# A change to a kernel

A Trainium2 kernel in raw Bass. Each change is traced through the code before it is run; then its result is given, and at the end why.

## The inputs

From the reference program:

~~~python
D_MODEL = 1024
BATCH = 1
SEQ = 512
DEPTH = 2
CTX_LEN = 256
GRID_W = 64
N_MIXERS = 2
N_HEADS = 8
HEAD_DIM = 64
V_DIM = 2 * HEAD_DIM
QK_WIDTH = N_HEADS * 2 * HEAD_DIM
V_WIDTH = N_HEADS * V_DIM
ROPE_THETA = 10000.0
ROPE_PAIRS = HEAD_DIM // 4
N_FOURIER_GROUPS = 4
FOURIER_GROUP = D_MODEL // N_FOURIER_GROUPS
D_FF = 2816
N_MOD = 9
Q_BLOCK = 128
EPS = 1e-6
N_ATTN_LAYERS = (DEPTH + N_MIXERS - 1) // N_MIXERS
N_FOURIER_LAYERS = DEPTH // N_MIXERS
DEPTH_2 = 1
NSA_HEADS = 8
NSA_KV_HEADS = 2
NSA_GROUP = NSA_HEADS // NSA_KV_HEADS
SWA_HEADS = 8
SWA_KV_HEADS = 2
SWA_GROUP = SWA_HEADS // SWA_KV_HEADS
NSA_WIDTH = NSA_HEADS * HEAD_DIM
SWA_WIDTH = SWA_HEADS * HEAD_DIM
NSA_KV_WIDTH = NSA_KV_HEADS * HEAD_DIM
SWA_KV_WIDTH = SWA_KV_HEADS * HEAD_DIM
CMP_LEN = 32
CMP_STRIDE = 16
CMP_HIDDEN = 256
SLC_LEN = 64
SLC_TOPK = 8
NSA_WINDOW = 256
SLC_QUERY_CHUNK = 64
SWA_WINDOW = 128
BAND_BLOCK = 128
N_GROUPS = 4
EXPERTS_PER_GROUP = 8
EXPERT_TOPK = 2
EXPERT_FF = 256
def setup_inputs(seed=0):
    out = dict(first_inputs(seed))
    for name, value in second_inputs(seed + 1).items():
        if name != "x":
            out[name + "_2"] = value
    return out
def setup_inputs(seed=0):
    import zlib
    import numpy as np
    out = dict(_drawn_inputs(seed))
    spreads = {}
    factors = {'attn_q_g': 4.855,
     'attn_k_g': 4.042,
     'attn_lam_q1': 3.201,
     'attn_lam_k1': 3.914,
     'attn_lam_q2': 3.43,
     'attn_lam_k2': 5.482,
     'norm_mix_g_2': 4.053,
     'cmp_pos_k_2': 6.729,
     'b_group_2': 27.456,
     'b_expert_2': 20.81,
     'norm_final_g_2': 8.048,
     'cmp_pos_v_2': 5.382,
     'sinks_2': 8.0,
     'norm_ffn_g_2': 5.878}
    for name, (base, spread) in spreads.items():
        noise = np.random.default_rng([zlib.crc32(name.encode()), seed]).standard_normal(out[name].shape)
        drawn = base * np.exp(spread * noise) if base else spread * noise
        out[name] = jnp.asarray(drawn.astype(out[name].dtype))
    for name, factor in factors.items():
        out[name] = (out[name] * factor).astype(out[name].dtype)
    return out
~~~

## The kernel

This version passes the check below. Parts that the changes do not touch are left out, as marked.

~~~python
from collections import namedtuple
from contextlib import ExitStack
import numpy as np
import concourse.bass as bass
from concourse import mybir
F32 = mybir.dt.float32
F32R = mybir.dt.float32r
ALU = mybir.AluOpType
ACT = mybir.ActivationFunctionType
AX_X = mybir.AxisListType.X
ds = bass.ds
P = 128
D = 1024
# ... lines 14 to 16 left out
NT = NX + NY
# ... lines 18 to 27 left out
MOE_BLOCKS = EXPERTS + EXTRAS
PAIRS = MOE_BLOCKS // 2
# ... lines 30 to 40 left out
        self.sem = ctx.enter_context(nc.semaphore(name))
        self.at = 0
# ... lines 43 to 65 left out
def build(nc, io, ctx):
    def sb(name, shape, at=ctx, dtype=F32):
# ... lines 68 to 100 left out
    slot_rows = ctx.enter_context(nc.sbuf_tensor("slot_rows", [P, 2, PAIRS], mybir.dt.uint32))
# ... lines 102 to 110 left out
    def placed(name, at, shape, dtype=F32):
# ... lines 112 to 126 left out
    def xin(n):
        return work[:, 8 * D:9 * D] if n % 2 == 0 else tmp[:].rearrange("p a n -> p (a n)")[:, 0:D]
    hbuf = h = big = work = rope = mod_w = cond_row = None
    def stage_buffers(tag, which=("big", "work"), own=None):
        nonlocal hbuf, h, big, work, rope, mod_w, cond_row
# ... lines 132 to 135 left out
        if "work" not in which:
# ... lines 137 to 139 left out
        work = sb("work" + tag, [P, 12 * NT], own)
        mod_w = [work[:, b * 3 * D:(b + 1) * 3 * D].rearrange("p (a k) -> p a k", a=3) for b in range(2)]
        cond_row = work[:, 6 * D:8 * D].rearrange("p (c k) -> p c k", c=2)
# ... lines 143 to 150 left out
    turn_ev = [count(f"turned_copied{s}") for s in range(1)]
# ... lines 152 to 157 left out
    dve_chain = count("vector_step")
# ... lines 159 to 183 left out
    hidden_mm = count("expert_gate_and_up_products")
# ... lines 185 to 267 left out
    def step(ins):
        ins.then_inc(dve_chain.sem, 1)
        dve_chain.at += 1
    def steps_done(eng):
        eng.wait_ge(dve_chain.sem, dve_chain.at)
# ... lines 273 to 301 left out
        at = ds(tile, n)
# ... lines 303 to 323 left out
    def opening(nxt, scratch, homes, w_high, h_high, h_low, gain, shift):
# ... lines 325 to 342 left out
        opened = {"pe": turn_done + proj_done + slab_done,
                  "vector": hidden_low + act_done + added + mod_used + [mod_summed],
                  "scalar": raw_done + exp_done + turn_ev}
# ... lines 346 to 481 left out
        def vector_part(vector):
# ... lines 483 to 499 left out
            def scale_in(c, k):
                a, n = STREAMS[c]
                vector.scalar_tensor_tensor(full[:, k, a:a + n], xs[:, k, a:a + n], gain[:, k, c:c + 1], spread_row(c),
# ... lines 503 to 541 left out
        tables.at = 32
        mod_landed[0].at, mod_landed[1].at = 32, 48
        silu_done.at = 1
        loaded.at = 16
        small_landed.at = 32
        return Opening(order, sync_part, sums, before_step, before_second, scalar_part, vector_part)
    def split_ahead(eng, phases, split, item, before=None, early=False, pause=None):
# ... lines 549 to 580 left out
    def feed_forward(name, i, cols, gain, shift, gate, nxt, mod=None, opened=None, table=None):
# ... lines 582 to 597 left out
        entry = None if opened is None else opening(opened, scratch, (hidden_at, hidden_at + cuts[0] * cols * 4), w_high,
                                                    h_high, h_low, gain, shift)
# ... lines 600 to 646 left out
        with nc.Block() as block:
# ... lines 648 to 818 left out
            def _(vector):
# ... lines 820 to 874 left out
                else:
                    invert_roots(vector, cols)
                    for c, (a, n) in enumerate(streams):
                        vector.wait_ge(nm["spread"].sem, x0 + c + 1)
                        for k in range(KD + 1):
                            if k < KD:
                                vector.scalar_tensor_tensor(full[:, k, a:a + n], xy[:, k, a:a + n], gain[:, k, c:c + 1],
# ... lines 882 to 919 left out
    def first_mixer(nxt):
        gain, shift, gate = mod_gain[0][:, 1], chunk(0, 3), chunk(0, 5)
# ... lines 922 to 939 left out
        for name, at in homes.items():
# ... lines 941 to 981 left out
        with nc.Block() as block:
# ... lines 983 to 1180 left out
            def _(vector):
# ... lines 1182 to 1191 left out
                def scale_in(k, c):
                    a, n = STREAMS[c]
                    vector.scalar_tensor_tensor(full[:, k, a:a + n], xy[:, k, a:a + n], gain[:, k, c:c + 1],
# ... lines 1195 to 1282 left out
        with nc.Block() as block:
# ... lines 1284 to 1507 left out
    def fourier_mixer(nxt):
        gain, shift, gate = mod_gain[1][:, 1], chunk(1, 3), chunk(1, 5)
# ... lines 1510 to 1528 left out
        with nc.Block() as block:
# ... lines 1530 to 1648 left out
            def _(vector):
                def scale_in(k):
                    vector.scalar_tensor_tensor(full[:, k, :], xy[:, k, 0:NX], gain[:, k, 0:1], spread_row(0), ALU.mult, ALU.mult)\
# ... lines 1652 to 1706 left out
    def mixer_inputs(gain, F, G, full, split_h, split_w, V2, kcT, vc, nxt):
# ... lines 1708 to 1726 left out
        t0, q0, k0, u0, v0, y0, s0 = (c.at for c in (tables, loaded, t1_done[0], turn_done[0], turn_ev[0], dve_chain, nm["sums"]))
# ... lines 1728 to 1732 left out
        with nc.Block() as block:
# ... lines 1734 to 1756 left out
            def _(pe):
# ... lines 1758 to 1816 left out
                pe.wait_ge(dve_chain.sem, y0 + 2)
                values(0)
                pe.wait_ge(raw_done[0].sem, r0[0] + 2 * turns + 2)
                pe.wait_ge(turn_ev[0].sem, v0 + 1)
# ... lines 1821 to 1823 left out
                pe.wait_ge(turn_ev[0].sem, v0 + 3)
# ... lines 1825 to 1836 left out
            def _(scalar):
# ... lines 1838 to 1864 left out
                scalar.activation(gates[:].rearrange("p h b t -> p t (h b)"),
                                  ps[:, 4, :].rearrange("p (t n) -> p t n", t=TT)[:, :, 0:3 * HEADS],
                                  ACT.Sigmoid).then_inc(turn_ev[0].sem, 1)
# ... lines 1868 to 1875 left out
                for v in range(2):
                    scalar.wait_ge(turn_done[0].sem, u0 + v + 2)
                    scalar.activation(hidT[:, v, :, :], ps[:, 7 - 3 * v, 0:4 * NB].rearrange("p (k n) -> p k n", k=2),
                                      ACT.Copy).then_inc(turn_ev[0].sem, 1)
# ... lines 1880 to 1887 left out
            def _(vector):
# ... lines 1889 to 1894 left out
                for k in range(KD + 1):
                    if k < KD:
                        vector.scalar_tensor_tensor(full[:, k, :], xy[:, k, 0:NX], gain[:, k, 0:1], spread_row(0),
# ... lines 1898 to 1919 left out
                for i, (a, b, high) in enumerate(v_parts):
                    vector.wait_ge(high_done[0].sem, b0[0] + turns + i + 1)
                    vector.tensor_tensor(v_low[:, a:b, :], raw[:, a:b, :], high.bitcast(F32), ALU.subtract).then_inc(dve_chain.sem, 1)
# ... lines 1923 to 1946 left out
        turn_ev[0].at += 3
        high_done[0].at += 2
        dve_chain.at += 2
# ... lines 1950 to 1986 left out
    def branches(block, F, V2, kcT, vc, Oab, O_high, O_low, w_high, w_low):
# ... lines 1988 to 2012 left out
        def probs(q, b, br):
            return work[:, where[q, b, br]:where[q, b, br] + width(br, q)]
# ... lines 2015 to 2202 left out
    def router_tables():
        o, tabs = 4 * D, []
        for name in ROUTER:
            n = int(np.prod(io[name].shape[1:]))
            dst = work[:, o:o + n]
# ... lines 2208 to 2210 left out
    def merge_and_route(block, G, O_high, O_low, U_high, U_low, w_high, w_low):
        TT = NX // P
        NE, NG, PER = EXPERTS, GROUPS, EXPERTS // GROUPS
        def part(n):
            o[0] += n
            return work[:, o[0] - n:o[0]]
        wr, rb, rev, base, slot_no, before, slot_table = (dst for dst, _, _ in router_tables())
        o = [4 * D + sum(int(np.prod(dst.shape[1:])) for dst, _, _ in router_tables())]
        slot_in_pair, pair_first = slot_table[:, 0:P], slot_table[:, P:P + PAIRS + 1]
        row_ids = slot_table[:, P + PAIRS + 1:P + PAIRS + 1 + 4 * TT].rearrange("p (a c) -> p a c", a=2)
        partition = slot_table[:, P + PAIRS + 1 + 4 * TT:P + PAIRS + 2 + 4 * TT]
# ... lines 2222 to 2228 left out
        hT = work[:, 0:TT * D].rearrange("p (t d) -> p t d", t=TT)
# ... lines 2230 to 2238 left out
        reached = part(NA * (PAIRS + 1)).rearrange("p (c n) -> p c n", c=NA)
        in_pair = part(NA * PAIRS).rearrange("p (c n) -> p c n", c=NA)
        pair_no, place = part(NA), part(NA)
        placed = part(NA * P).rearrange("p (c n) -> p c n", c=NA)
        ids = part(NA * 2 * PAIRS).rearrange("p (c n) -> p c n", c=NA)
        rowsf = part(2 * PAIRS)
        extraf = part(EXTRAS)
        assert o[0] <= 8 * D
        t0, p0, e0, u0, v0 = (c.at for c in (tables, proj_done[0], exp_done[0], turn_done[0], turn_ev[0]))
        c0, z0, o0, r0, n0 = counted.at, scaled.at, fm["wo_product"].at, fm["wo_added"].at, list(ring.n)
        h0, l0, g0, j0, m0 = fm["wo_high"].at, fm["wo_low"].at, in_high.at, in_low.at, merged.at
        full = [work[:, 8 * D + b * NX:8 * D + (b + 1) * NX] for b in range(2)]
# ... lines 2251 to 2254 left out
        gain = gains2[:, 1]
        def turned(i):
            return ps[:, 2 * (i % 2):2 * (i % 2) + 2, :].rearrange("p b n -> p (b n)")
        if True:
            @block.sync
            def _(sync):
# ... lines 2261 to 2275 left out
                for i in range(TT):
                    sync.wait_ge(turn_ev[0].sem, v0 + i + 1)
# ... lines 2278 to 2282 left out
            def _(vector):
# ... lines 2284 to 2331 left out
                mark.append(dve_chain.at)
# ... lines 2333 to 2343 left out
                mark.append(dve_chain.at)
                one(vector.tensor_tensor(v[:, 7, :], v[:, 5, :], v[:, 3, :], ALU.subtract))
                mark.append(dve_chain.at)
# ... lines 2347 to 2349 left out
                mark.append(dve_chain.at)
                vector.wait_ge(counted.sem, c0 + 2)
                step(vector.tensor_tensor(past[0:NE], slot_no[0:NE, 0:EXTRAS], ps[0:NE, 5, 2 * P:2 * P + EXTRAS], ALU.is_ge))
                mark.append(dve_chain.at)
# ... lines 2354 to 2367 left out
                step(vector.tensor_tensor(reached, slot.unsqueeze(2).to_broadcast([P, NA, PAIRS + 1]),
                                          pair_first.unsqueeze(1).to_broadcast([P, NA, PAIRS + 1]), ALU.is_ge))
                steps_done(vector)
                step(vector.reduce_sum(pair_no, reached[:, :, 1:PAIRS + 1], AX_X))
                step(vector.tensor_tensor(in_pair, reached[:, :, 0:PAIRS], reached[:, :, 1:PAIRS + 1], ALU.subtract))
                steps_done(vector)
                step(vector.scalar_tensor_tensor(place, pair_no, -float(P), slot, ALU.mult, ALU.add))
                for a in range(2):
                    step(vector.tensor_tensor(ids[:, :, a * PAIRS:(a + 1) * PAIRS], in_pair,
                                              row_ids[:, a, :].unsqueeze(2).to_broadcast([P, NA, PAIRS]), ALU.mult))
                steps_done(vector)
                for c in (slice(0, NA // 2), slice(NA // 2, NA)):
                    step(vector.tensor_tensor(placed[:, c], slot_in_pair.unsqueeze(1).to_broadcast([P, NA // 2, P]),
                                              place[:, c].unsqueeze(2).to_broadcast([P, NA // 2, P]), ALU.is_equal))
                    halves.append(dve_chain.at)
                mark.append(dve_chain.at)
# ... lines 2384 to 2388 left out
                step(vector.tensor_scalar(rowsf, ps[:, 6, 0:2 * PAIRS], float(NO_ROW), None, ALU.add))
                steps_done(vector)
                step(vector.tensor_copy(slot_rows[:].rearrange("p a n -> p (a n)"), rowsf))
                mark.append(dve_chain.at)
# ... lines 2393 to 2398 left out
            def _(scalar):
# ... lines 2400 to 2405 left out
                for m in range(KD):
# ... lines 2407 to 2412 left out
                    scalar.activation(gained[:, m, :], xy[:, m, 0:NX], ACT.Copy, scale=gain[:, m, 0:1]).then_inc(scaled.sem, 1)
                token_roots(scalar, NX)
                scalar.wait_ge(nm["rooted"].sem, nm["rooted"].at + 2)
                for i in range(TT):
                    scalar.wait_ge(turn_done[0].sem, u0 + i + 1)
                    scalar.activation(hT[:, i, :], turned(i), ACT.Copy, scale=inverse[:, 1, i:i + 1]).then_inc(turn_ev[0].sem, 1)
                scalar.wait_ge(dve_chain.sem, mark[0])
                scalar.activation(gs[:, :, 8:8 + NG], gs[:, :, 8:8 + NG], ACT.Exp).then_inc(exp_done[0].sem, 1)
                for i in range(TT, 2 * TT):
                    scalar.wait_ge(turn_done[0].sem, u0 + i + 1)
                    scalar.activation(rows_of(i - TT), turned(i).rearrange("p (k n) -> p k n", k=KD), ACT.Copy).then_inc(turn_ev[0].sem, 1)
                scalar.wait_ge(dve_chain.sem, mark[2])
                scalar.activation(v[:, 8, :], v[:, 7, :], ACT.Exp).then_inc(exp_done[0].sem, 1)
            @block.tensor
            def _(pe):
# ... lines 2428 to 2434 left out
                def turn(i, src):
                    if i >= 2:
                        pe.wait_ge(turn_ev[0].sem, v0 + i - 1)
# ... lines 2438 to 2446 left out
                pe.wait_ge(bm["out_copied"].sem, bm["out_copied"].at)
                for m in range(KD):
                    if m % 2 == 0:
                        pe.wait_ge(fm["wo_low"].sem, l0 + 1 + m // 2)
                    if m >= 4:
                        pe.wait_ge(merged.sem, m0 + m - 3)
                    for n, k in enumerate((0, 1, 2, 4, 5, 6, 3, 7)):
                        if m == 0 and n in (0, 6, 7):
                            pe.wait_ge(in_low.sem, j0 + max(n, 5) + 1)
                        mm = three(ps[:, 2 * (m % 4) + k // 4, :], m, k, O_high, O_low, k % 4 == 0, k % 4 == 3)
                    mm.then_inc(fm["wo_product"].sem, 1)
                for m in range(KD):
                    if m % 2 == 0:
                        pe.wait_ge(fm["wo_low"].sem, l0 + 5 + m // 2)
                    if m >= 4:
                        pe.wait_ge(fm["wo_added"].sem, r0 + m - 3)
                    for k in range(KD):
                        if m == 0:
                            pe.wait_ge(in_low.sem, j0 + KD + k + 1)
                        mm = three(ps[:, m % 4, :], m, k, U_high, U_low, k == 0, k == KD - 1)
                    mm.then_inc(fm["wo_product"].sem, 1)
                    if m == 2:
                        pe.wait_ge(tables.sem, t0 + 16 * len(ROUTER))
                    if m >= 2:
                        choose(m - 2)
                choose(KD - 2)
                sum_squares(pe, NX, KD)
                choose(KD - 1)
                for i in range(TT):
                    turn(i, gained)
                pe.wait_ge(dve_chain.sem, mark[1])
                for i in range(TT):
                    for j in range(i + 1):
                        pe.matmul(nearer[:, i, :], before if j == i else ones[:], hot[:, j, :],
                                  start=(j == 0), stop=(j == i))
                for i in range(TT):
                    mm = pe.matmul(ps[0:NE, 5, P:2 * P], hot[:, i, :], ones[:], start=(i == 0), stop=(i == TT - 1))
                mm.then_inc(counted.sem, 1)
                for i in range(TT, 2 * TT):
                    turn(i, xy)
                pe.wait_ge(dve_chain.sem, mark[3])
                blocks = extra[0:NE, 0:1]
                pe.matmul(ps[0:NE, 5, 2 * P:2 * P + EXTRAS], before[0:NE, 0:NE], blocks.to_broadcast([NE, EXTRAS]), start=True, stop=False)
                pe.matmul(ps[0:NE, 5, 2 * P:2 * P + EXTRAS], ident[0:NE, 0:NE], blocks.to_broadcast([NE, EXTRAS]), start=False, stop=True)
                pe.matmul(ps[:, 5, 3 * P:3 * P + NE], blocks.to_broadcast([NE, P]), before[0:NE, 0:NE], start=True, stop=True)\
                    .then_inc(counted.sem, 1)
                pe.wait_ge(dve_chain.sem, mark[4])
                pe.matmul(ps[:, 4, 2 * P:2 * P + EXTRAS], ones[0:NE, :], past[0:NE], start=True, stop=True)\
                    .then_inc(counted.sem, 1)
                keep_busy(pe, 20, 7)
                for c in range(NA):
                    if c % (NA // 2) == 0:
                        pe.wait_ge(dve_chain.sem, halves[c // (NA // 2)])
                    mm = pe.matmul(ps[:, 6, 0:2 * PAIRS], placed[:, c, :], ids[:, c, :], start=(c == 0), stop=(c == NA - 1))
                mm.then_inc(counted.sem, 1)
            @block.gpsimd
            def _(gpsimd):
                gpsimd.wait_ge(nm["sums"].sem, nm["sums"].at + 1)
                for b in range(2):
                    gpsimd.memset(xin(b), 0.0).then_inc(rows_cleared.sem, 1)
                gpsimd.wait_ge(rows_cleared.sem, 2)
                gpsimd.wait_ge(rows_stored.sem, 16 * TT)
                gpsimd.wait_ge(dve_chain.sem, mark[6])
                for n in range(2):
                    gather_rows(gpsimd, n)
        tables.at += 16 * len(ROUTER)
        proj_done[0].at += 1
        exp_done[0].at += 2
        turn_done[0].at += 2 * TT
        turn_ev[0].at += 2 * TT
        counted.at += 4
        squares_taken()
        normed(0)
        scaled.at += KD
        fm["wo_product"].at += 2 * KD
        fm["wo_added"].at += KD
        for c in (in_high, in_low):
            c.at += 2 * KD
        merged.at += KD
    def gather_rows(gpsimd, n):
# ... lines 2527 to 2535 stand in the diff
        hidden = [work[:, 3 * D + (2 + b) * 2 * P:3 * D + (3 + b) * 2 * P] for b in range(2)]
        act = [work[:, 4 * D + b * 2 * P:4 * D + (b + 1) * 2 * P].rearrange("p (f n) -> p f n", f=2) for b in range(2)]
        rows_ps = ps[:, 0:2, :].rearrange("p b n -> p (b n)")
        turned_ps = [ps[:, 4, 0:P], ps[:, 7, 0:P]]
        y_ps = ps[:, 5:7, :].rearrange("p b n -> p (b n)")
        def in_order(turn, gate_up, hidden_turn, down):
            turn(0)
            for n in range(NP):
                gate_up(n)
                if n + 1 < NP:
# ... lines 2546 to 2552 stand in the diff
                    pair = (2 * n, 2 * n + 1)
                    if ORDER[2 * n] >= EXPERTS:
                        continue
                    sync.wait_ge(hidden_mm.sem, n - 1)
                    for j in pair:
                        load_expert(sync, j, down=False)
                    for j in pair:
                        if j >= DN_SLOTS:
                            sync.wait_ge(y_mm.sem, (j - DN_SLOTS) // 2 * 2 + 2)
                            load_expert(sync, j, gate_up=False)
            @block.gpsimd
            def _(gpsimd):
                def scatter_rows(n):
                    for c in (y_by_act, y_by_vec):
                        gpsimd.wait_ge(c.sem, n + 1)
                    gpsimd.indirect_dma_start(io["pair_rows"], bass.IndirectOffsetOnAxis(slot_rows[:, 1, SEQ[n]:SEQ[n] + 1], 0),
                                              y[n % 2], None, bounds_check=2 * NX - 1, oob_is_err=False)\
                        .then_inc(y_stored[n % 2].sem, 16)
                def load_extras(n):
                    for j in (2 * n, 2 * n + 1):
                        c = ORDER[j] - EXPERTS
                        gpsimd.wait_ge(hidden_mm.sem, (j - GU_SLOTS) // 2 + 1)
                        gpsimd.indirect_dma_start(gate_up_slot(j), None, io["w_exp_gu"].rearrange("e p n -> (e p) n"),
                                                  bass.IndirectOffsetOnAxis(extra_rows[:, c:c + 1], 0),
                                                  bounds_check=EXPERTS * P - 1, oob_is_err=False)\
                            .then_inc(extra_gu_landed[j % 2].sem, 16)
                        if j >= DN_SLOTS:
                            gpsimd.wait_ge(y_mm.sem, (j - DN_SLOTS) // 2 * 2 + 2)
                        gpsimd.indirect_dma_start(down_slot(j), None, io["w_exp_dn"].rearrange("e p n -> (e p) n"),
                                                  bass.IndirectOffsetOnAxis(extra_rows[:, c:c + 1], 0),
                                                  bounds_check=EXPERTS * P - 1, oob_is_err=False)\
                            .then_inc(extra_dn_landed[j % 2].sem, 16)
                for n in range(NP):
                    if n + 2 < NP:
                        gpsimd.wait_ge(rows_turned.sem, n + 1)
                        gather_rows(gpsimd, n + 2)
                    if n > 0:
                        scatter_rows(n - 1)
                    if n + 2 < NP and SEQ[n + 2] >= EXPERTS // 2:
                        load_extras(n + 2)
                scatter_rows(NP - 1)
            @block.tensor
            def _(pe):
                def weights_landed(j, slots, landed, extra_landed):
                    if ORDER[j] >= EXPERTS:
                        pe.wait_ge(extra_landed[j % 2].sem, 16 * ((ORDER[j] - EXPERTS) // 2 + 1))
                    else:
                        uses = sum(ORDER[i] < EXPERTS for i in range(j % slots, j + 1, slots))
                        pe.wait_ge(landed[j % slots].sem, 16 * uses)
                def turn(n):
                    pe.wait_ge(x_landed[n % 2].sem, 16 * (n // 2 + 1))
                    if n > 0:
                        for c in (rows_by_act, rows_by_vec):
                            pe.wait_ge(c.sem, n)
                    for k in range(KD):
                        mm = pe.transpose(rows_ps[:, k * P:(k + 1) * P], xin(n)[:, k * P:(k + 1) * P], ident[:])
                    mm.then_inc(rows_turned.sem, 1)
                def gate_up(n):
                    weights_landed(2 * n, GU_SLOTS, gu_landed, extra_gu_landed)
                    weights_landed(2 * n + 1, GU_SLOTS, gu_landed, extra_gu_landed)
                    for c in (rows_by_act, rows_by_vec):
                        pe.wait_ge(c.sem, n + 1)
                    if n >= 2:
                        pe.wait_ge(hidden_done.sem, 2 * (n - 1))
                    for k in range(KD):
                        for b in range(2):
                            w = gate_up_slot(2 * n + b).rearrange("p (k n) -> p k n", k=KD)
                            mm = pe.matmul(ps[b * CAP:(b + 1) * CAP, 2 + n % 2, :], gT[:, k, b * CAP:(b + 1) * CAP],
                                           w[:, k, :], start=(k == 0), stop=(k == KD - 1))
                    mm.then_inc(hidden_mm.sem, 1)
                def hidden_turn(n):
                    if n > 0:
                        pe.wait_ge(hidden_copied.sem, 2 * n)
                    for f in range(2):
                        pe.wait_ge(hidden_done.sem, 2 * n + f + 1)
                        pe.transpose(turned_ps[f], hidden[n % 2][:, f * P:(f + 1) * P], ident[:]).then_inc(hidden_turned.sem, 1)
                def down(n):
                    weights_landed(2 * n, DN_SLOTS, dn_landed, extra_dn_landed)
                    weights_landed(2 * n + 1, DN_SLOTS, dn_landed, extra_dn_landed)
                    if n > 0:
                        for c in (y_by_act, y_by_vec):
                            pe.wait_ge(c.sem, n)
                    for f in range(2):
                        pe.wait_ge(hidden_copied.sem, 2 * n + f + 1)
                        for a in range(2):
                            for b in range(2):
                                w = down_slot(2 * n + b).rearrange("p (f n) -> p f n", f=2)
                                mm = pe.matmul(y_ps[b * CAP:(b + 1) * CAP, a * HF:(a + 1) * HF],
                                               act[n % 2][:, f, b * CAP:(b + 1) * CAP], w[:, f, a * HF:(a + 1) * HF],
                                               start=(f == 0), stop=(f == 1))
# ... lines 2643 to 2648 stand in the diff
                def turn(n):
                    scalar.wait_ge(rows_turned.sem, n + 1)
                    if n > 0:
                        scalar.wait_ge(hidden_mm.sem, n)
                    scalar.activation(gT[:, 0:KD // 2, :].rearrange("p k n -> p (k n)"), rows_ps[:, 0:HF], ACT.Copy)\
                        .then_inc(rows_by_act.sem, 1)
                def gate_up(n):
                    scalar.wait_ge(hidden_mm.sem, n + 1)
                    if n >= 2:
                        scalar.wait_ge(hidden_done.sem, 2 * (n - 1))
                    for f in range(2):
                        at = slice(f * P, (f + 1) * P)
                        scalar.activation(gate[n % 2][:, at], ps[:, 2 + n % 2, at], ACT.Silu).then_inc(gate_done.sem, 1)
                def hidden_turn(n):
                    pass
                def down(n):
                    scalar.wait_ge(y_mm.sem, 2 * n + 1)
                    if n >= 2:
                        scalar.wait_ge(y_stored[n % 2].sem, 16 * (n // 2))
                    scalar.activation(y[n % 2][:, 0:HF], y_ps[:, 0:HF], ACT.Copy).then_inc(y_by_act.sem, 1)
                in_order(turn, gate_up, hidden_turn, down)
            @block.vector
            def _(vector):
                def turn(n):
                    vector.wait_ge(rows_turned.sem, n + 1)
                    if n > 0:
                        vector.wait_ge(hidden_mm.sem, n)
                    vector.tensor_copy(gT[:, KD // 2:KD, :].rearrange("p k n -> p (k n)"), rows_ps[:, HF:D])\
                        .then_inc(rows_by_vec.sem, 1)
                def gate_up(n):
                    if n >= 2:
                        vector.wait_ge(hidden_turned.sem, 2 * (n - 1))
                    for f in range(2):
                        at = slice(f * P, (f + 1) * P)
                        vector.wait_ge(gate_done.sem, 2 * n + 2)
                        vector.tensor_tensor(hidden[n % 2][:, at], gate[n % 2][:, at], ps[:, 2 + n % 2, (2 + f) * P:(3 + f) * P], ALU.mult)\
                            .then_inc(hidden_done.sem, 1)
                def hidden_turn(n):
                    if n >= 2:
                        vector.wait_ge(y_mm.sem, 2 * (n - 1))
                    for f in range(2):
                        vector.wait_ge(hidden_turned.sem, 2 * n + f + 1)
                        vector.tensor_copy(act[n % 2][:, f, :], turned_ps[f]).then_inc(hidden_copied.sem, 1)
                def down(n):
                    vector.wait_ge(y_mm.sem, 2 * n + 2)
                    if n >= 2:
                        vector.wait_ge(y_stored[n % 2].sem, 16 * (n // 2))
                    vector.tensor_copy(y[n % 2][:, HF:D], y_ps[:, HF:D]).then_inc(y_by_vec.sem, 1)
                turn(0)
                for n in range(NP):
                    gate_up(n)
                    hidden_turn(n)
# ... lines 2701 to 2716 stand in the diff
                for i in range(TT):
                    for r in range(2):
                        a = r * NX + i * P
                        sync.dma_start(Y[:, r, i, :], io["pair_rows"][a:a + P, :]).then_inc(y_read[i].sem, 16)
                for i in range(TT):
                    sync.wait_ge(scaled.sem, s0 + i + 1)
                    sync.dma_start(io["out"][i * P:(i + 1) * P, :], Y[:, 0, i, :]).then_inc(out_done.sem, 16)
                sync.wait_ge(out_done.sem, 16 * TT)
            @block.scalar
            def _(scalar):
                scalar.activation(warm[:, 0:1], eps[:], ACT.Sqrt)
                for i in range(TT):
                    scalar.wait_ge(added[0].sem, a0 + i + 1)
                    if i >= 2:
                        scalar.wait_ge(nm["squared"].sem, q0 + i - 1)
                    scalar.activation(square[i % 2], Y[:, 0, i, :], ACT.Square, accum_out=sums[:, i:i + 1]).then_inc(nm["squared"].sem, 1)
                    scalar.wait_ge(nm["squared"].sem, q0 + i + 1)
                    scalar.activation(sums[:, i:i + 1], sums[:, i:i + 1], ACT.Sqrt, bias=eps[:, 0:1], scale=1.0 / D)\
                        .then_inc(nm["rooted"].sem, 1)
            @block.vector
            def _(vector):
                def weigh(i):
                    vector.wait_ge(y_read[i].sem, 32)
                    step(vector.scalar_tensor_tensor(rows_of(i), Y[:, 0, i, :].rearrange("p (k n) -> p k n", k=KD),
                                                     share[:, 0, i:i + 1], rows_of(i), ALU.mult, ALU.add))
                    steps_done(vector)
                    vector.scalar_tensor_tensor(Y[:, 0, i, :].rearrange("p (k n) -> p k n", k=KD),
                                                Y[:, 1, i, :].rearrange("p (k n) -> p k n", k=KD), share[:, 1, i:i + 1],
                                                rows_of(i), ALU.mult, ALU.add).then_inc(added[0].sem, 1)
                def finish(i):
                    vector.wait_ge(nm["rooted"].sem, r0 + i + 1)
                    step(vector.reciprocal(inverse[:, 1, i:i + 1], sums[:, i:i + 1]))
                    steps_done(vector)
                    vector.scalar_tensor_tensor(Y[:, 0, i, :], Y[:, 0, i, :], inverse[:, 1, i:i + 1], gain, ALU.mult, ALU.mult)\
                        .then_inc(scaled.sem, 1)
                vector.wait_ge(tables.sem, t0 + 16)
                for i in range(TT):
                    weigh(i)
                    if i > 0:
                        finish(i - 1)
                finish(TT - 1)
    def two(w, a=0):
        return [(s, w[a + s]) for s in range(2)]
    def chunk(i, j):
        return mods[i][:, j * KD:(j + 1) * KD, :]
    feed_forward("ffn1", 0, NT, mod_gain[0][:, 0], chunk(0, 0), chunk(0, 2), two(io["w_qk"]), mod=0,
                 opened=first_gu("ffn1", 0))
    first_mixer(first_gu("ffn2", 0))
    feed_forward("ffn2", 0, NX, mod_gain[0][:, 2], chunk(0, 6), chunk(0, 8), first_gu("ffn1", 1), mod=1)
    feed_forward("ffn1", 1, NX, mod_gain[1][:, 0], chunk(1, 0), chunk(1, 2), two(io["w_f"]), table=(feature_table, io["dft_feature"]))
    fourier_mixer(first_gu("ffn2", 1))
    feed_forward("ffn2", 1, NX, mod_gain[1][:, 2], chunk(1, 6), chunk(1, 8), two(io["w_in"]))
    own = stage_buffers("_2", ("big",))
    F = big[:, 0:16 * NX].rearrange("p (k n) -> p k n", k=16)
    G = big[:, 16 * NX:32 * NX].rearrange("p (k n) -> p k n", k=16)
    V2 = rope[:].rearrange("p a n -> p (a n)")[:, 0:12 * P].rearrange("p (t n) -> p t n", t=4)
    split_h = [placed(f"mixer_h_{p}", at * 1024, [P, KD, NX], F32R) for p, at in (("high", 72), ("low", 88))]
    split_w = [placed(f"mixer_w_{p}", at * 1024, [P, 2, SLOT], F32R) for p, at in (("high", 104), ("low", 120))]
    mixer_inputs(gains2[:, 0], F, G, G[:, 0:KD], split_h, split_w, V2, kc_sb[:], vc_sb[:], two(io["w_ab"]))
    stage_buffers("_2", ("work",), own)
    Oab = hbuf[:, 0:KD * NX].rearrange("p (k n) -> p k n", k=KD)
    work_at = nc.sbuf_base - 12 * NT * 4
    hbuf_at = work_at - KD * NT * 4
    big_at = hbuf_at - (4 * NX + 16 * D) * 4
    def over(name, at, shape):
        return nc.alloc_sbuf_tensor_at(name, shape, F32R, offset=at)[:]
    O_high = over("branch_out_high", big_at, [P, KD, NX])
    O_low = over("branch_out_low", hbuf_at, [P, KD, NX])
    U_high = over("merged_high", big_at + 4 * D * 4, [P, KD, NX])
    U_low = over("merged_low", work_at, [P, KD, NX])
    w_high = [placed("merge_w_high0", 136 * 1024, [P, SLOT], F32R), over("merge_w_high1", hbuf_at + KD * NX * 4, [P, SLOT])]
    w_low = [nc.alloc_sbuf_tensor_at(f"merge_w_low{s}", [P, SLOT], F32R, offset=ring_at + s * SLOT * 4)[:] for s in range(2)]
# ... lines 2789 to 2796 stand in the diff
    w = w.reshape(k // P, P, m // P // per, per, P)
    return np.ascontiguousarray(w.transpose(2, 1, 3, 0, 4)).reshape(m // P // per, P, per * k)
def columns(v):
    v = v.reshape(v.shape[:-1] + (-1, P))
    return np.ascontiguousarray(np.moveaxis(v, -1, 0))
def layouts(a):
    L = {}
    n = np.arange(P)
    L["bones"] = (n[:, None] // HD == n[None, :] // HD).astype(np.float32)
    L["ident"] = np.eye(P, dtype=np.float32)
    L["lam"] = np.broadcast_to(np.stack([a["attn_lam_" + i][0] for i in ("q1", "k1", "q2", "k2")]), (P, 4, HD))
    L["qk_gain_swapped"] = np.stack([np.tile(a["attn_" + i + "_g"][0], 2) for i in "qk"], axis=1)\
        .reshape(4, 2, HD // 4, 2)[:, ::-1].reshape(P, 2)
    L["qk_gain"] = np.stack([np.tile(a["attn_" + i + "_g"][0], 2) for i in "qk"], axis=1)
    L["sub_gain"] = a["attn_sub_g"][0][:, None]
    pairs = HD // 4
    inv_freq = np.float32(10000.0) ** (-(np.arange(pairs, dtype=np.float32) / pairs))
    tok = np.arange(NX)
    place = np.stack([tok // 64, tok % 64]).astype(np.float32)
    angle = (place[(n % HD) // 32] * inv_freq[n % pairs][:, None]).astype(np.float32)
    sign = np.where((n // pairs) % 2, 1.0, -1.0)[:, None]
    L["rope"] = np.stack([np.cos(angle), sign * np.sin(angle)], axis=1).astype(np.float32)
    qkv = a["attn_w_qkv"][0]
    L["w_qk"] = slabs(qkv[:, 0:2 * D], 2)
    L["w_v"] = np.ascontiguousarray(qkv[:, 2 * D:].reshape(KD, P, 4, 2 * P).transpose(2, 1, 0, 3)).reshape(4, P, -1)
    L["w_o"] = slabs(a["attn_w_o"][0], 2)
    L["w_f"] = slabs(a["fourier_w"][0], 2)
    W = D // 4
    f, t = np.arange(W), np.arange(NX)
    af, at = 2 * np.pi * (np.outer(f, f) % W) / W, 2 * np.pi * (np.outer(t, t) % NX) / NX
    L["dft_feature"] = (np.concatenate([np.cos(af), np.sin(af)], 1) / np.sqrt(W)).astype(np.float32)\
        .reshape(2, P, 2 * W).transpose(1, 0, 2)
    L["dft_token"] = (np.stack([np.cos(at), -np.sin(at)]) / np.sqrt(NX)).astype(np.float32)\
        .reshape(2, NX // P, P, NX).transpose(2, 0, 1, 3)
    L["final_gain"] = np.broadcast_to(a["norm_final_g_2"].reshape(1, D), (P, D))
    L["gains2"] = np.stack([columns(a[k].reshape(D)) for k in ("norm_mix_g_2", "norm_ffn_g_2", "norm_final_g_2")],
                           axis=1)[..., None]
    w = a["w_in_2"][0]
    edges = np.cumsum([0, 512, 128, 128, 128, 128, 128, 128, 24, 512, 128, 128, 2048])
    qa, kcmp, vcmp, kslc, vslc, kwin, vwin, gn, qb, kb, vb, gm = (w[:, x:y] for x, y in zip(edges[:-1], edges[1:]))
    def paired(m):
        return m.reshape(-1, 2, 4, HD).transpose(0, 2, 1, 3).reshape(-1, 8 * HD)
    def doubled(m):
        return np.repeat(m.reshape(-1, 2, 1, HD), 2, axis=2).reshape(-1, 4 * HD)
    pad = np.zeros((D, P - gn.shape[1]), np.float32)
    L["w_in"] = slabs(np.concatenate([paired(qa), paired(qb), kslc, kwin, kb, doubled(kcmp), doubled(vcmp), gn, pad, gm],
                                     axis=1), 2)
    L["w_v2"] = np.concatenate([vslc, vwin, vb], axis=1).reshape(KD, P, 3 * P).transpose(1, 0, 2)
    L["w_ab"] = slabs(np.concatenate([paired(a[k][0].T).T for k in ("w_a_2", "w_b_2")], axis=0), 2)
    L["w_o2"] = slabs(a["w_o_2"][0], 2)
    LP = CMP_LEN // 2
    L["cmp_w1"] = np.stack([a[f"cmp_w1_{v}_2"][0].reshape(LP, P, CMP_HIDDEN).transpose(1, 0, 2) for v in "kv"], axis=1)
    L["cmp_w2"] = np.stack([a[f"cmp_w2_{v}_2"][0].reshape(2, P, HD).transpose(1, 0, 2) for v in "kv"], axis=1)
    pos = np.stack([a[f"cmp_pos_{v}_2"][0].reshape(LP, P).T for v in "kv"], axis=1)
    L["cmp_pos"] = np.repeat(pos[..., None], CMP_BLOCKS, axis=3)
    p = np.arange(P)[:, None]
    def distances(before, window):
        d = before + p - np.arange(before + P)[None, :]
        return np.where((d >= 0) & (d < window), d, 1e35)
    L["dist"] = np.concatenate([distances(NX - P, NX), distances(NSA_WINDOW, NSA_WINDOW),
                                distances(SWA_WINDOW, SWA_WINDOW)], axis=1).astype(np.float32)
    end = np.arange(CMP_BLOCKS) * CMP_STRIDE + CMP_LEN - 1
    dc = (np.arange(4)[None, :, None] * P + p[:, :, None]) - end
    L["dist_cmp"] = np.where(dc >= 0, dc, 1e35).astype(np.float32)
    slope = 2.0 ** (-8.0 * np.arange(1, 17) / 16)
    L["slopes"] = np.broadcast_to(-np.concatenate([slope[8:], slope[:8]]).astype(np.float32), (P, 16))
    L["sinks"] = np.broadcast_to(a["sinks_2"][0], (P, 8))
    L["w_route"] = np.concatenate([a["w_group_2"][0], a["w_expert_2"][0]], axis=1).reshape(KD, P, -1).transpose(1, 0, 2)
    L["b_route"] = np.broadcast_to(np.concatenate([a["b_group_2"][0], a["b_expert_2"][0]]), (P, GROUPS + EXPERTS))
    L["rev"] = np.broadcast_to(np.arange(EXPERTS, 0, -1, dtype=np.float32), (P, EXPERTS))
    gu = np.concatenate([a["w_gate_e_2"][0], a["w_up_e_2"][0]], axis=2)
    L["w_exp_gu"] = gu.reshape(EXPERTS, KD, P, 4 * P).transpose(0, 2, 1, 3).reshape(EXPERTS, P, 4 * KD * P)
    L["w_exp_dn"] = a["w_down_e_2"][0].reshape(EXPERTS, 2, P, D).transpose(0, 2, 1, 3).reshape(EXPERTS, P, 2 * D)
    L["expert_base"] = np.broadcast_to(CAP * np.arange(EXPERTS, dtype=np.float32), (P, EXPERTS))
    token = np.arange(P)[:, None] + P * np.arange(NX // P)[None, :]
    ids = np.concatenate([token, token, token, token + NX], axis=1) - NO_ROW
    L["slot_table"] = np.concatenate([np.broadcast_to(np.arange(P), (P, P)),
                                      np.broadcast_to(P * np.arange(PAIRS + 1), (P, PAIRS + 1)),
                                      ids, np.arange(P)[:, None]], axis=1).astype(np.float32)
    L["block_numbers"] = np.broadcast_to(np.arange(EXTRAS, dtype=np.float32), (P, EXTRAS))
# ... lines 2877 to 2911 left out
~~~

## The check

Each version is built for the chip and then run in the instruction-level simulator with its race detector on. The run must end, and the outputs must be finite and agree with the reference within bounds. A version can fail by a data race, a semaphore race, a deadlock, NaN or inf, wrong values, a read of memory that it has not written, or a refusal by the build. The simulator fills memory that was never written with NaN and refuses most reads of bytes that still belong to an earlier tile.

## Change 1, to the kernel above

~~~diff
--- before.py
+++ after.py
@@ -2527,9 +2527,10 @@
         gpsimd.indirect_dma_start(xin(n), None, io["token_rows"],
                                   bass.IndirectOffsetOnAxis(slot_rows[:, 0, SEQ[n]:SEQ[n] + 1], 0),
                                   bounds_check=NX - 1, oob_is_err=False).then_inc(x_landed[n % 2].sem, 16)
-    def experts():
+    def experts(block):
         NP = PAIRS
         HF = D // 2
+        routed = dve_chain.at
         gT = work[:, 0:D].rearrange("p (k n) -> p k n", k=KD)
         y = [work[:, (1 + b) * D:(2 + b) * D] for b in range(2)]
         gate = [work[:, 3 * D + b * 2 * P:3 * D + (b + 1) * 2 * P] for b in range(2)]
@@ -2546,7 +2547,7 @@
                     turn(n + 1)
                 hidden_turn(n)
                 down(n)
-        with nc.Block() as block:
+        if True:
             @block.sync
             def _(sync):
                 for n in range(2, NP):
@@ -2643,6 +2644,8 @@
                             if f == 1:
                                 mm.then_inc(y_mm.sem, 1)
                 keep_busy(pe, 30, 7)
+                pe.wait_ge(turn_ev[0].sem, turn_ev[0].at)
+                pe.wait_ge(dve_chain.sem, routed)
                 in_order(turn, gate_up, hidden_turn, down)
             @block.scalar
             def _(scalar):
@@ -2701,16 +2704,17 @@
                     if n + 1 < NP:
                         turn(n + 1)
                     down(n)
-    def combine():
+    def combine(block):
         TT = NX // P
         Y = big[:, 0:2 * TT * D].rearrange("p (r t d) -> p r t d", r=2, t=TT)
         square = [big[:, (2 * TT + b) * D:(2 * TT + b + 1) * D] for b in range(2)]
-        gain = work[:, 0:D]
+        gain = work[:, 7 * D:8 * D]
         sums = inverse[:, 0, 0:TT]
         t0, s0, a0, q0, r0 = tables.at, scaled.at, added[0].at, nm["squared"].at, nm["rooted"].at
-        with nc.Block() as block:
+        if True:
             @block.sync
             def _(sync):
+                sync.wait_ge(hidden_mm.sem, PAIRS - 1)
                 sync.dma_start(gain, io["final_gain"]).then_inc(tables.sem, 16)
                 for b in range(2):
                     sync.wait_ge(y_stored[b].sem, 16 * (PAIRS // 2))
@@ -2789,8 +2793,8 @@
     with nc.Block() as block:
         branches(block, F, V2, kc_sb[:], vc_sb[:], Oab, O_high, O_low, w_high, w_low)
         merge_and_route(block, G, O_high, O_low, U_high, U_low, w_high, w_low)
-    experts()
-    combine()
+        experts(block)
+        combine(block)
     own.close()
 def slabs(w, per):
     k, m = w.shape
~~~

### Trace

1. Hunks in order.
 - `experts(block)` takes the open block; `routed = dve_chain.at` is read on entry.
 - `with nc.Block()` in experts becomes `if True:`, so the block boundary between merge_and_route and experts goes.
 - PE gets two waits after `keep_busy(pe, 30, 7)`: turn_ev[0] and dve_chain.
 - `combine(block)`: `gain` moves from `work[:, 0:D]` to `work[:, 7 * D:8 * D]`; its block goes too; sync gets `sync.wait_ge(hidden_mm.sem, PAIRS - 1)` before the gain DMA.
 - Both calls move into the block that holds branches and merge_and_route.

2. Are the values of `.at` right when the new waits are emitted? In merge_and_route the vector body fills `mark` and `halves`, and the later scalar, tensor and gpsimd bodies index them, so a body runs when it is decorated. `turn_ev[0].at += 2 * TT` follows the bodies and precedes experts, so the new PE wait is v0 + 8 with TT = 4. Scalar increments turn_ev once for each i in 0..3 (hT) and 4..7 (rows_of): exactly 8. `routed` is the running count of `dve_chain` through merge. Both targets are reachable and neither is short.

3. PSUM at the seam. PE `turn(0)` writes `rows_ps = ps[:, 0:2, :]`. In merge `turned(i)` alternates banks 0-1 and 2-3; i = 6 uses 0-1, i = 7 uses 2-3. Scalar evacuates both with `.then_inc(turn_ev[0].sem, 1)`, and the wait for v0 + 8 covers i = 7. Gate_up(0) and gate_up(1) use banks 2 and 3, also covered. Banks 4, 5 and 6 were read by vector, for example `rowsf, ps[:, 6, 0:2 * PAIRS]` inside a `step`; `routed` covers that read before `turned_ps[0]` (bank 4) and `y_ps` (banks 5-6) are written. The printed reads all close.

4. `keep_busy(pe, 30, 7)` stands before the two waits. Can it collide in bank 7? Merge already has `keep_busy(pe, 20, 7)` between the `past` product and the `placed` products. After it the printed vector read is of bank 6, and scalar's remaining work is rows_of from banks 0-3 and an Exp on SBUF. No printed reader of bank 7 arises between the two. The helper's body is left out; by its argument the bank is 7.

5. SBUF `work[:, 0:4D]`. hT fills it, and sync DMAs it out to token_rows. Experts writes gT (0:D), y (D:3D), gate and hidden (3D:4D). Is the store finished first? Gpsimd does `gpsimd.wait_ge(rows_stored.sem, 16 * TT)` before `gather_rows(gpsimd, 0)`; the gather raises x_landed[0]; PE waits 16 there before `turn(0)`; `rows_turned` then admits scalar and vector to gT. The Trainium skill's DMA page says the full count of 16 means that all data landed, and four stores with a target of 64 need all of them. Gate waits hidden_mm, y waits y_mm: both later on the chain. Closed.

6. `act` is `work[:, 4D:4D + 512]`, over the router tables. Their readers are PE (`wr`, `before`) and vector. Vector writes act only after `hidden_turned` 1. PE completes its matmuls in program order by the skill's TensorE page, so its earlier reads of the tables are over; vector's own earlier steps are below `routed`. Closed.

7. `extra_rows` and `slot_rows` read by gpsimd. Merge waits `dve_chain` only up to `mark[6]` before the first two gathers, while lines 2393 to 2398 follow that mark and are left out. Could load_extras read a late write there? Its first use comes after `gpsimd.wait_ge(rows_turned.sem, 1)` in trip n = 0, and rows_turned rises after PE passed `dve_chain >= routed`. Every stepped write by vector is therefore ordered ahead. `slot_rows` itself lies before mark[6].

8. xin buffers. Gathers 0 and 1 stay in merge behind rows_cleared; gather 2 waits rows_turned 1, so PE has read xin(0). A middle trip n = 5 gathers 7 after rows_turned 6, which freed xin(1). The last gather is in trip NP - 3. Nothing here relied on the lost boundary.

9. Weight slots. Sync's loop starts at n = 2, skips a pair with `ORDER[2 * n] >= EXPERTS`, and waits `hidden_mm` at n - 1 before it loads any other; earlier pairs are loaded before experts. The down loads with j >= DN_SLOTS wait y_mm. Those orders did not come from the block boundary, and PE waits for the landed counts. Slot addresses are left out.

10. New gain home, 7D:8D. Who else uses it? Merge's scratch runs up to `assert o[0] <= 8 * D`, so placed, ids or rowsf may lie there. Their last use is PE's placed products and vector steps; hidden_mm at PAIRS - 1 is raised by PE well after `routed`. In experts the printed buffers end at 4.5D and resume at xin(0) = 8D. The old home 0:D is gT, which the last turn and gate_up still use, so the move removes that clash. The last gate_up and down may run beside the DMA; their printed buffers in work avoid 7D:8D. Could a weight slot be there? The first pairs' slots are filled before experts, while merge scratch occupies this region, so this is unlikely, though the lines are hidden.

11. Combine's Y and square lie in big. Y loads wait both `y_stored[b]` at 16·(PAIRS/2), hence every scatter; each scatter waits y_by_act and y_by_vec, which wait y_mm. The last y_mm follows all expert matmuls, so any slot in big is no longer read. DRAM pair_rows is complete before being read. `square[i % 2]` is written after added[0], later still. `rows_of(i)` from scalar reaches vector through PE's turn_ev wait, rows_turned, and later y_read.

12. Reused semaphores. `scaled` gets KD increments from scalar in merge, then TT from vector in combine; the first group precedes PE's turns, so no s0 + i + 1 wait can be met by it early. `tables` gains 16 from gain only after hidden_mm, and PE consumed the router's total at m = 2. dve_chain is raised by vector alone among the printed lines, and steps_done keeps one running count. `nm["squared"]` and `nm["rooted"]` use bases after squares_taken() and normed(0), and scalar's merge waits on rooted precede its turns. `inverse[:, 1, i]` is rewritten by vector only after scalar's hT scaling, through the same chain. `sums` lies in `inverse[:, 0]`, written after added[0].

13. Is there a cycle? PE waits on scalar's eight turns and vector's steps, which precede both engines' experts code. The turns depend on PE's earlier transposes, and vector's on counted c0 + 4, which PE raised before the waits. Sync's hidden_mm wait for PAIRS - 1 follows its loads; PE needs no later sync work for that gate_up. The final `out_done` wait still ends the output.

14. Weighing. The boundaries' work is carried by PE's two waits and by x_landed, rows_turned, hidden_mm and y_stored. The riskiest new access is PE's first transpose into banks 0-1 and the expert writes behind it; `pe.wait_ge(turn_ev[0].sem, turn_ev[0].at)` with `dve_chain >= routed` closes it. The gain DMA into 7D:8D comes next, closed by hidden_mm as far as the printed buffers show. The hidden slot addresses and helpers leave some doubt. The forecast is a pass.

Verdict before the run: it passes the check (chance of passing: 85 in 100).

### Result

The version passed the check. It also gave the right result on a Trainium2 chip.

## Why change 1 passed

A near version failed with a data race:

~~~text
RaceCondition: Single-core race (core 0)
WRITE(work_2) without proper synchronization with prior op WRITE(work_2) which is DVE instruction #2150, but this WRITE is only synchronized with DVE instructions through #2144. The current op is SDMA packets on HWDGE queue of SP (qSPDynamicHW) engines 0,1,2,3,4,5,6,7,8,9,10,11,12,13,14,15 (#371 on engine 0).
Prior Instruction I-19794 : DVE TensorCopy wait:S[expert_gate_and_up_products]>=21 out=[dt.float32@work_2_set+512:[[9216, 128], [1, 512]]] in=[dt.float32@ps_set+512:[[4096, 128], [1, 512]]]  update:S[pair_rows_copied_by_vector]++1
[cut]
~~~

From that version to this one:

~~~diff
--- before.py
+++ after.py
@@ -2709,5 +2709,5 @@
         Y = big[:, 0:2 * TT * D].rearrange("p (r t d) -> p r t d", r=2, t=TT)
         square = [big[:, (2 * TT + b) * D:(2 * TT + b + 1) * D] for b in range(2)]
-        gain = work[:, 0:D]
+        gain = work[:, 7 * D:8 * D]
         sums = inverse[:, 0, 0:TT]
         t0, s0, a0, q0, r0 = tables.at, scaled.at, added[0].at, nm["squared"].at, nm["rooted"].at
@@ -2715,4 +2715,5 @@
             @block.sync
             def _(sync):
+                sync.wait_ge(hidden_mm.sem, PAIRS - 1)
                 sync.dma_start(gain, io["final_gain"]).then_inc(tables.sem, 16)
                 for b in range(2):
~~~

The easiest place to break was the gain load in `combine`. Without a block boundary, sync can reach it while the last pairs still run. `gain = work[:, 7 * D:8 * D]` keeps it right. In the printed expert code `work` is used in 0:4.5D and again from 8D, so nothing printed there touches 7D:8D.

The near version loaded `final_gain` into `work[:, 0:D]`, which is `gT`. The message names the pair: an SP-queue DMA write, and a DVE TensorCopy at offset 512, 512 wide, waiting for the gate-and-up count to reach 21. That is the vector half of `turn(21)`, `gT[:, KD // 2:KD, :]`. The DMA was ordered only through DVE #2144, the copy is #2150.

The added `sync.wait_ge(hidden_mm.sem, PAIRS - 1)` would not make `0:D` safe alone: it shows `gate_up(PAIRS - 2)` done, and `turn(PAIRS - 1)` may be writing `gT` then. Whether it would cover the copy named, `turn(21)`, depends on the value of `PAIRS`, which is not printed. It does place the load after merge's scratch, because PE waits for `routed` before any expert product. Move without wait, and wait without move: not run.

The rule comes from the message and the code: with no block boundary between, a DMA write needs a wait that covers another engine's earlier writes of those bytes.

The trace in hindsight. The forecast was right. Step 10 decided it: it saw that 0:D is `gT`, "which the last turn and gate_up still use, so the move removes that clash", and the near version's message confirms a clash there with a turn, `turn(21)`; whether that is the last turn is not printed. The recounts agree: 8 turn increments, 64 for the stores, `act` ending at 4.5D, `mark[6]` after `slot_rows`, 4 increments of `counted`.

Steps 4, 7, 9 and 10 rested partly on left-out lines: `keep_busy`, the writer of `extra_rows`, the first loads and the slot addresses. Step 10's view that a weight slot at 7D is "unlikely" is an inference. The pass settles these doubts for the simulator's check, and the chip run gave a right result.

To carry over. When a block boundary between two phases is removed, list the waits that precede each DMA in the later phase and check that they cover the last writer and reader of its destination; if they do not, see whether a buffer that is idle by then is available.
